# A change to a kernel

A Trainium2 kernel in raw Bass. Each change is traced through the code before it is run; then its result is given, and at the end why.

## The inputs

From the reference program:

~~~python
D_MODEL = 1024
BATCH = 1
SEQ = 2048
DEPTH = 1
DEC_BATCH = 8
DEC_SEQ = 4
PAST_LEN = 16384
PAGE_SIZE = 128
MIX_W = D_MODEL
H_GLA = 4
DV_GLA = MIX_W // 2 // H_GLA
DK_GLA = DV_GLA // 2
GLA_RANK = 16
GLA_TAU = 16.0
H_GDN = 4
DK_GDN = MIX_W // 2 // H_GDN
DV_GDN = DK_GDN
GDN_CONV_W = 4
D_FF = ((8 * D_MODEL // 3) + 127) // 128 * 128
FFN_CONV_W = 3
CHUNK = 32
EPS = 1e-6
GLA_QK = H_GLA * DK_GLA
GLA_V = H_GLA * DV_GLA
GDN_QK = H_GDN * DK_GDN
GDN_V = H_GDN * DV_GDN
GDN_CONV_C = 2 * GDN_QK + GDN_V
IN_SIZES = [GLA_QK, GLA_QK, GLA_V, GLA_V, GLA_RANK, GDN_CONV_C, GDN_V, H_GDN, H_GDN]
N_IN = sum(IN_SIZES)
IN_IDX = list(np.cumsum(IN_SIZES)[:-1].tolist())
kernel_name = "hymba_gla_gdn_convffn_step"
_drawn_inputs = setup_inputs
def setup_inputs(seed: int = 0) -> dict:
    key = jax.random.key(seed)
    ks = jax.random.split(key, 24)
    nrm = jax.random.normal
    f32 = jnp.float32
    dt_min, dt_max = 0.001, 0.1
    dt0 = jnp.exp(jax.random.uniform(ks[13], (DEPTH, H_GDN), f32) * (np.log(dt_max) - np.log(dt_min)) + np.log(dt_min))
    return {
        "x_prompt": nrm(ks[0], (BATCH, SEQ, D_MODEL), f32),
        "x_sample": nrm(ks[1], (DEC_BATCH, DEC_SEQ, D_MODEL), f32),
        "state_gla": 0.3 * nrm(ks[2], (DEPTH, DEC_BATCH, H_GLA, DK_GLA, DV_GLA), f32),
        "state_gdn": 0.1 * nrm(ks[3], (DEPTH, DEC_BATCH, H_GDN, DK_GDN, DV_GDN), f32),
        "state_gdn_conv": nrm(ks[4], (DEPTH, DEC_BATCH, GDN_CONV_W - 1, GDN_CONV_C), f32),
        "state_ffn_conv": nrm(ks[5], (DEPTH, DEC_BATCH, FFN_CONV_W - 1, 2 * D_FF), f32),
        "norm1_g": 1.0 + 0.02 * nrm(ks[6], (DEPTH, D_MODEL), f32),
        "w_in": nrm(ks[7], (DEPTH, D_MODEL, N_IN), f32) * D_MODEL ** -0.5,
        "gla_w_a2": nrm(ks[8], (DEPTH, GLA_RANK, GLA_QK), f32) * GLA_RANK ** -0.5,
        "gla_b_a": 0.1 * nrm(ks[9], (DEPTH, GLA_QK), f32),
        "gla_norm_g": 1.0 + 0.02 * nrm(ks[10], (DEPTH, DV_GLA), f32),
        "gdn_conv_w": nrm(ks[11], (DEPTH, GDN_CONV_W, GDN_CONV_C), f32) * GDN_CONV_W ** -0.5,
        "gdn_a_log": jnp.log(jax.random.uniform(ks[12], (DEPTH, H_GDN), f32, 1.0, 16.0)),
        "gdn_dt_bias": dt0 + jnp.log(-jnp.expm1(-dt0)),
        "gdn_norm_g": 1.0 + 0.02 * nrm(ks[14], (DEPTH, DV_GDN), f32),
        "w_out": nrm(ks[15], (DEPTH, MIX_W, D_MODEL), f32) * MIX_W ** -0.5,
        "norm2_g": 1.0 + 0.02 * nrm(ks[16], (DEPTH, D_MODEL), f32),
        "w_up": nrm(ks[17], (DEPTH, D_MODEL, 2 * D_FF), f32) * D_MODEL ** -0.5,
        "ffn_conv_w": nrm(ks[18], (DEPTH, FFN_CONV_W, 2 * D_FF), f32) * FFN_CONV_W ** -0.5,
        "w_down": nrm(ks[19], (DEPTH, D_FF, D_MODEL), f32) * D_FF ** -0.5,
        "norm_f_g": 1.0 + 0.02 * nrm(ks[20], (D_MODEL,), f32),
    }
def setup_inputs(seed=0):
    import zlib
    import numpy as np
    out = dict(_drawn_inputs(seed))
    spreads = {}
    factors = {'gla_norm_g': 6.229, 'gdn_norm_g': 7.196, 'norm2_g': 2.864, 'norm_f_g': 2.95}
    for name, (base, spread) in spreads.items():
        noise = np.random.default_rng([zlib.crc32(name.encode()), seed]).standard_normal(out[name].shape)
        drawn = base * np.exp(spread * noise) if base else spread * noise
        out[name] = __import__('jax').numpy.asarray(drawn.astype(out[name].dtype))
    for name, factor in factors.items():
        out[name] = (out[name] * factor).astype(out[name].dtype)
    return out
~~~

## The kernel

This version passes the check below. Parts that the changes do not touch are left out, as marked.

~~~python
import math
from contextlib import ExitStack
from functools import partial
from itertools import product as every
import concourse.bass as bass
from concourse import mybir
F32 = mybir.dt.float32
I32 = mybir.dt.int32
ALU = mybir.AluOpType
ACT = mybir.ActivationFunctionType
AX_X = mybir.AxisListType.X
D = 1024
T = 2048
NB, TS = 8, 4
S = NB * TS
C = 128
TILES = T // C
KT = D // C
H = 4
DKA, DV = 64, 128
RANK = 16
QKV = 3 * H * DV
CT = QKV // C
# ... lines 24 to 26 left out
GW = NIN // GROUPS
O_QA, O_VA, O_GA, O_LOW, O_QKV, O_Z, O_BETA, O_DEC = 0, 512, 1024, 1536, 1552, 3088, 3600, 3604
# ... lines 29 to 31 left out
NL = len(SPANS)
SAMPLE_LEVELS = [NL - 2, NL - 1]
E_LAST, E_ZERO = NL, NL + 1
LN_AND_EXP = "natural_log_exp_and_others"
NE = NL + 2
ROUND = 3
# ... lines 38 to 41 left out
UW = T // 4 + S // 2
YT = TILES + 1
A_MQ_GLA, A_MV_GLA, A_TAPS, A_WU, A_X = 9216, 10240, 10752, 11588, 14080
# ... lines 45 to 50 stand in the diff
    cwt = arena[:, A_TAPS:A_TAPS + 2 * FT * 19].rearrange("p (c r) -> p c r", r=19)
    return xb, wu, cwt
def sample_states(arena):
    return [arena[:, at:at + n * NB * DV].rearrange("p (h b v) -> p h b v", h=n, b=NB) for at, n in ((0, 2), (4096, H))]
def mixers(nc, arena, s_states_out, x_prompt, x_sample, x_t, state_gla, state_gdn, state_conv, norm1_g, w_in, w_a2, b_a,
           gla_g, conv_w, a_log, dt_bias, gdn_g, w_out, norm2_g, resid, hn_t,
           gla_p, gdn_p, conv_p, conv_s, w_up, ffn_taps):
    with ExitStack() as ctx:
        def sb(name, shape, dt=F32):
            return ctx.enter_context(nc.sbuf_tensor(name, shape, dt))
        bank = [ctx.enter_context(nc.psum_tensor(f"mixer_bank{i}", [C, 512], F32)) for i in range(8)]
        w = arena[:, :].rearrange("p (k n) -> p k n", k=KT)
        ident = sb("ident", [C, C])
# ... lines 64 to 68 left out
        cols_s = sb("cols_s", [C, NB, S])
# ... lines 70 to 76 left out
        alog = sb("alog", [C, H])
        dtb = sb("dtb", [C, H])
        expa = sb("expa", [C, H])
# ... lines 80 to 85 left out
        yn = xr
        hs = yo[:, :].rearrange("p (k i) -> p k i", k=KT)
# ... lines 88 to 100 left out
        ex = sb("ex", [C, NE, 2, C])
# ... lines 102 to 104 left out
        q0 = sb("q0", [C, 2, C])
# ... lines 106 to 111 left out
        tbeta, dabs, dexp, dln, drel, gg, gcol, gend, nbeta, hbeta, egcol, begcol, gdist, gdec = (
# ... lines 113 to 116 left out
        cv = sb("cv", [C, CT, C])
        th = sb("th", [C, CT, C])
        th_s = xc[:, :, :].rearrange("p k i -> p (k i)")[:, 0:CT * S].rearrange("p (c i) -> p c i", c=CT)
        egrow = sb("egrow", [C, H, C])
# ... lines 121 to 137 left out
        taps = [v.rearrange("p h v -> p (h v)") for v in (osq[0], osq[1], ug[:, :, :])]
# ... lines 139 to 146 left out
        hs_gla, hs_gdn = sample_states(arena)
        mq_gdn = after_w(8192, H * NB * S, H, NB, S)
        mq_gla = after_w(A_MQ_GLA, H * NB * S, H, NB, S)
        mkf_gdn = after_w(2048, H * NB * S, H, NB, S)
        mk_gdn = arena[:, 2048:3072].rearrange("p (b v) -> p b v", b=NB)
# ... lines 152 to 157 left out
        uu_s = ltm[:, 0, :]
        kh_s = kh[:, 0, :]
# ... lines 160 to 171 left out
        s_consts_loaded = sem("consts_loaded")
# ... lines 173 to 177 left out
        s_expa_made = sem("expa_made")
# ... lines 179 to 185 left out
        s_turned = sem("turned")
# ... lines 187 to 229 left out
        s_egrow_made = sem("egrow_made")
# ... lines 231 to 234 left out
        s_dmin_made = sem("dmin_made")
# ... lines 236 to 239 left out
        s_kh_made = sem("kh_made")
# ... lines 241 to 254 left out
        s_og_done = sem("og_done")
        s_sg_done = sem("sg_done")
        s_sg_new = sem("sg_new")
        s_hk_done = sem("hk_done")
# ... lines 259 to 262 left out
        s_od_done = sem("od_done")
        s_sd_done = sem("sd_done")
        s_sd_scaled = sem("sd_scaled")
        s_sd_new = sem("sd_new")
# ... lines 267 to 281 left out
        s_y_half_turned = sem("y_half_turned")
        s_hs_half = sem("hs_half")
        s_y_turned = sem("y_turned")
        s_hs_made = sem("hs_made")
# ... lines 286 to 288 left out
        s_st_loaded = sem("st_loaded")
        s_masked_qk = sem("masked_qk")
        s_masked_kf = sem("masked_kf")
        s_masked_k = sem("masked_k")
        s_sg_scaled = sem("sg_scaled")
# ... lines 294 to 296 left out
        s_hs_cleared = sem("hs_cleared")
# ... lines 298 to 301 left out
        s_held = sem("held")
        s_sides_cleared = sem("sides_cleared")
        s_mv_made = sem("mv_made")
# ... lines 305 to 311 left out
        def heads(b):
            return bank[b][:, :].rearrange("p (h i) -> p h i", h=H)
        def which(t):
            return t if isinstance(t, int) else None
        def strip(b, h):
            return bank[b][S * h:S * h + S, 0:DV]
# ... lines 318 to 327 left out
        def level_out(a, l, e, N):
            n = N // 2 if l < NL else N
            c0 = 128 * (a % ROUND) if l < NL else 256
# ... lines 331 to 343 left out
        def _(sp):
# ... lines 345 to 437 left out
            for g in range(2):
                for half, part, slot in X_PARTS:
                    c0 = 2 * N0 * g + N0 * part
# ... lines 441 to 456 left out
            sp.wait_ge(s_sg_new, TILES)
            sp.wait_ge(s_sd_new, TILES)
# ... lines 459 to 472 left out
            for i in range(4, 16):
# ... lines 474 to 478 left out
                    sp.wait_ge(s_states_stored, 16 * (H + 1))
# ... lines 480 to 490 stand in the diff
            sp.wait_ge(s_states_stored, 16 * (H + 1))
# ... lines 492 to 495 left out
        def _(gp):
            gp.memset(ident[:, :], 0.0).then_inc(s_ident_made, 1)
# ... lines 498 to 537 left out
            def mixer(t, n, sample, out):
# ... lines 539 to 555 left out
                for a, l in enumerate(inv):
# ... lines 557 to 562 left out
                    if not turned_later:
                        if a >= 2:
                            gp.wait_ge(s_dx_done, base + a - 1)
                            gp.sem_inc(s_held, 1)
# ... lines 567 to 571 left out
            gp.memset(mq_gla[:, :, :, :], 0.0).then_inc(s_hs_cleared, 1)
# ... lines 573 to 580 left out
            difference(b[T2], b[B22], b[T1]).then_inc(s_early_step, 1)
            difference(b[T3], b[B22], b[T3]).then_inc(s_early_step, 1)
# ... lines 583 to 588 stand in the diff
            def project(m, part, N):
                g, quarter = divmod(part, 4)
                if part == 0:
                    pe.wait_ge(s_hn_out, m)
                if quarter == 0:
# ... lines 594 to 601 left out
                    if g == 5 and m >= 3:
                        pe.wait_ge(s_hs_made, m - 2)
# ... lines 604 to 608 left out
            def project_sample(part):
# ... lines 610 to 618 left out
                for g in range(4):
                    c0 = (4 * r + g) * GW
# ... lines 621 to 636 left out
            def project_sample_out(first, last):
                for i in range(first, last):
# ... lines 639 to 645 left out
                    for half in range(2):
                        r = slice(S * (2 * e + half), S * (2 * e + half) + S)
                        x = pe.matmul(bank[0][r, 0:256], mixt[k // H][:, k % H, 0:S],
                                      chunk[:, 256 * half:256 * half + 256], start=(k == 0), stop=(k == KT - 1))
                    x.then_inc(s_wo_used, 1)
            def y_turn(t, N, half):
                if half == 0:
# ... lines 653 to 659 stand in the diff
                if t is not 0:
# ... lines 661 to 668 left out
            def mixer(t, n, sample, fill, turn_y, following):
# ... lines 670 to 673 left out
                pe.wait_ge(s_sd_new, t)
                for p in range(3):
                    if p == 2:
                        pe.wait_ge(s_mix_out, 2 * t)
                    for g in range(4):
                        c0 = O_QKV + (4 * p + g) * C
# ... lines 680 to 704 left out
                half = (len(levels) + 1) // 2
# ... lines 706 to 742 left out
                def gla_out():
# ... lines 744 to 746 left out
                    pe.wait_ge(s_sg_new, t)
# ... lines 748 to 752 left out
                    x.then_inc(s_og_done, 1)
                def sample_gla_out(part):
                    if part == 0:
                        pe.wait_ge(s_ked_out, n)
                        pe.wait_ge(s_gla_loaded, 16 * H)
                        pe.wait_ge(s_masked_qk, 1)
# ... lines 759 to 762 left out
                    if part == 3:
                        pe.wait_ge(s_va_copied, n)
                        pe.wait_ge(s_at_level, (NL + 1) * t + len(levels) + 1)
                        for h in range(H):
# ... lines 767 to 774 stand in the diff
                for h in range(H):
                    x = pe.transpose(heads(3)[0:N, h, :], cv[:, 4 + h, 0:N], ident[:, :])
# ... lines 777 to 781 left out
                for h in range(H):
# ... lines 783 to 789 stand in the diff
                    for h in range(H):
                        x = pe.matmul(heads(2)[:, h, :], cv[:, 4 + h, :], hgdn[:, h, :], start=True, stop=True)
                    x.then_inc(s_hk_done, 1)
# ... lines 793 to 798 left out
                def turn_mixed(g):
                    pe.wait_ge(s_o_gated, 2 * t + g + 1)
                    if not sample and g == 0:
                        pe.wait_ge(s_sg_new, n)
# ... lines 803 to 805 left out
                def block_products(a, l, out, left, right, r, N):
# ... lines 807 to 810 left out
                    for b in range(0, N, width):
                        k = slice(b, b + width)
# ... lines 813 to 818 stand in the diff
                        turn_mixed(0)
# ... lines 820 to 823 left out
                    for h in range(H):
                        if a:
                            x = block_products(a, l, heads(5)[0:N, h], ltm[0:N, h], xi[0:N, h], 0, N)
# ... lines 827 to 832 stand in the diff
                        x.then_inc(s_xi_turned, 1)
                    if a == 1 and not sample:
                        turn_y(0)
# ... lines 836 to 863 left out
                    if a == 1 and not sample:
                        turn_y(1)
                        fill(24, 25)
                    if a or sample:
                        fill(23 + 2 * a, 24 + 2 * a)
# ... lines 869 to 884 stand in the diff
                for h in range(H):
                    x = pe.matmul(strip(2, h) if sample else heads(2)[:, h, :], xit[0:N, h, 0:N], vb[0:N, h, :],
                                  start=True, stop=True)
                x.then_inc(s_u_done, 1)
                fill(37, 38)
# ... lines 890 to 904 stand in the diff
                    turn_mixed(0)
# ... lines 906 to 919 left out
                x.then_inc(s_od_done, 1)
                fill(38, 40)
                if not sample:
# ... lines 923 to 949 stand in the diff
            for part in range(PARTS):
# ... lines 951 to 967 left out
            def fills(t, m, banks_free):
                def fill(i, j):
                    for part in range(i, j):
                        if part < 16 and part % 2 == 0:
                            if t is not None:
                                project_out(t, part // 2, C, banks_free)
                        elif m is not None:
                            (project_sample if m > TILES else partial(project, m, N=C))\
                                (part=part // 2 if part < 16 else part - 8)
                return fill
            def turn_y(t):
                def turn(half):
                    if t < TILES - 1:
                        pe.wait_ge(s_proj_out, GROUPS * (t + 1) + 3 + half)
                        y_turn(t, C, half)
                    elif half == 1:
                        pe.wait_ge(s_proj_out, GROUPS * (t + 1) + 8)
                        y_turn(t, C, 0)
                        y_turn(t, C, 1)
                return turn
# ... lines 988 to 1003 left out
        def _(act):
# ... lines 1005 to 1038 left out
            def mixer(t, n, sample, out, fill, front):
# ... lines 1040 to 1118 left out
                act.activation(tq[:, :, 0:N], cv[:, :, 0:N], ACT.Tanh, scale=0.5).then_inc(s_conv_tanh, 1)
                act.wait_ge(s_dmin_made, n)
                act.activation(dtt[0:N, :, 0:N], dtt[0:N, :, 0:N], ACT.Exp).then_inc(s_dtt_made, 1)
# ... lines 1122 to 1128 left out
                act.copy(ked[0:N, :], bank[6][0:N, 256:512]).then_inc(s_ked_out, 1)
# ... lines 1130 to 1136 left out
                def norm_k():
                    act.wait_ge(s_k_turned, n)
                    act.activation(ksq[0:N, :, :], heads(3)[0:N, :, :], ACT.Square).then_inc(s_k_squared, 1)
                    act.wait_ge(s_k_summed, n)
                    act.activation(kln[0:N, :], kss[0:N, :], ACT.Ln, bias=eps4[0:N, :]).then_inc(s_k_lned, 1)
                    act.wait_ge(s_k_lned, n)
                    act.wait_ge(s_beta_scaled, 2 * t)
                    act.activation(krr[0:N, :], kln[0:N, :], ACT.Exp, scale=-1.0)
# ... lines 1145 to 1152 stand in the diff
                    y_scaled(t, C)
                def inverse_rms(g, front):
                    act.wait_ge(s_o_summed, 2 * t + g + 1)
                    act.activation(o_lnm[0:N, g, :], o_ss[0:N, g, :], ACT.Ln, scale=1.0 / DV,
                                   bias=(eps, epsq)[g][0:N, :])\
                        .then_inc(s_o_lned, 1)
                    if front:
                        front(1)
                    act.wait_ge(s_o_lned, 2 * t + g + 1)
                    act.activation(o_rs[0:N, g, :], o_lnm[0:N, g, :], ACT.Exp, scale=-0.5)\
                        .then_inc(s_o_rsed, 1)
# ... lines 1164 to 1170 left out
                if not sample:
                    act.wait_ge(s_og_done, n)
# ... lines 1173 to 1178 left out
                for g in range(4, GROUPS - 1):
                    fill(g)
                if sample:
# ... lines 1182 to 1194 stand in the diff
                                   scale=gcols[:, g:g + 1])\
                        .then_inc(s_mix_out, 1)
                act.wait_ge(s_u_done, n)
                act.wait_ge(s_od_done, t)
                if sample:
# ... lines 1200 to 1202 left out
                    act.copy(uu_s, bank[2][:, 0:DV]).then_inc(s_us_out, 1)
# ... lines 1204 to 1206 left out
                act.wait_ge(s_od_done, n)
# ... lines 1208 to 1212 left out
                    act.wait_ge(s_masked_k, 1)
# ... lines 1214 to 1224 stand in the diff
            front_norm(2, C, range(3))
            def fills(n, m):
                def fill(g):
                    if g == 0:
                        act.wait_ge(s_turned, 5 * n)
                    if g == 1:
                        act.wait_ge(s_va_copied, n)
                    if g == 2:
                        act.wait_ge(s_gates_silu, 2 * n)
                    if g == 7:
                        act.wait_ge(s_d_rel, n)
                        act.wait_ge(s_gates_tanh, 3 * n)
                    evacuate(m, g, C)
                return fill
            def last_fill(g):
# ... lines 1240 to 1251 left out
                for i in range(4):
                    r, c0 = slice(S * i, S * i + S), (first + i) * GW
# ... lines 1254 to 1256 left out
            for t in range(1, TILES - 1):
                mixer(t, t + 1, False, True, fills(t + 1, t + 2),
                      lambda step, later=t + 3: front_norm(later, C, (step,)))
# ... lines 1260 to 1266 left out
        def _(dve):
# ... lines 1268 to 1272 left out
            def evacuate_out(t, e, N):
                dve.wait_ge(s_wo_used, 16 * (t - 1) + (16 if which(t) == YT else 8 * (e + 1)))
                if e == 0:
                    dve.wait_ge(s_hs_stored, 16 * t)
                    dve.wait_ge(s_xr_loaded, 16 * t)
                dve.sem_inc(s_held, 1)
                if which(t) == YT:
                    for half in range(2):
                        cols = slice(e * 512 + half * 256, e * 512 + half * 256 + 256)
                        r = S * (2 * e + half)
                        x = dve.tensor_tensor(yo[0:S, cols], bank[0][r:r + S, 0:256], xr[0:S, cols], ALU.add)
                    x.then_inc(s_out_out, 1)
                    return
                cols = slice(e * 512, e * 512 + 512)
                dve.tensor_tensor(yo[0:N, cols], bank[e if which(t) == TILES else 0][0:N, :], xr[0:N, cols], ALU.add)\
                    .then_inc(s_out_out, 1)
            def keep_y_half(t, N, b):
# ... lines 1290 to 1296 stand in the diff
                keep_y_half(t, N, 0)
                keep_y_half(t, N, 1)
            def mixer(t, n, sample, out, front):
# ... lines 1300 to 1305 left out
                dve.sem_inc(s_held, 1)
# ... lines 1307 to 1311 left out
                def turn_levels(first, last):
                    for a, l in list(enumerate(levels + [NL]))[first:last]:
                        dve.wait_ge(s_at_done, ROUNDS * t + a // ROUND + 1)
                        dve.wait_ge(s_at_level, (NL + 1) * t + a)
                        dve.sem_inc(s_held, 1)
# ... lines 1317 to 1406 left out
                half = (len(levels) + 1) // 2
# ... lines 1408 to 1440 left out
                dve.wait_ge(s_egrow_made, n)
# ... lines 1442 to 1446 left out
                x.then_inc(s_dmin_made, 1)
# ... lines 1448 to 1456 left out
                if sample:
                    turn_levels(0, len(levels))
                    evacuate_out(t, 0, C)
# ... lines 1460 to 1465 stand in the diff
                    .then_inc(s_lt_made, 1)
                dve.wait_ge(s_k_squared, n)
                dve.wait_ge(s_k_lned, t)
                dve.tensor_reduce(kss[0:N, :], ksq[0:N, :, :], AX_X, ALU.add).then_inc(s_k_summed, 1)
                dve.wait_ge(s_qk_done, n)
                dve.wait_ge(s_dti_made, n)
# ... lines 1472 to 1483 stand in the diff
                        .then_inc(s_kh_made, 1)
# ... lines 1485 to 1491 left out
                dve.tensor_tensor(vb[0:N, :, :], heads(4)[0:N, :, :],
                                  hbeta[0:N, :].unsqueeze(2).to_broadcast([N, H, DV]), ALU.mult)\
                    .then_inc(s_vb_made, 1)
# ... lines 1495 to 1512 stand in the diff
                        r = slice(64 * (h % 2), 64 * (h % 2) + 64)
                        x = dve.scalar_tensor_tensor(out=hgla[r, h, :], in0=hgla[r, h, :],
                                                     scalar=ex[r, E_ZERO, h // 2, C - 1:C],
                                                     in1=heads(7)[r, h, :], op0=ALU.mult, op1=ALU.add)
                    x.then_inc(s_sg_new, 1)
                def subtract_known():
                    dve.wait_ge(s_hk_done, n)
                    dve.wait_ge(s_beg_made, n)
                    dve.wait_ge(s_vb_made, n)
                    for h in range(H):
                        x = dve.scalar_tensor_tensor(out=vb[0:N, h, :],
                                                     in0=strip(2, h) if sample else heads(2)[0:N, h, :],
# ... lines 1525 to 1530 stand in the diff
                def gate_out(g):
# ... lines 1532 to 1541 left out
                for a, l in enumerate(reversed(levels)):
# ... lines 1543 to 1546 left out
                    if a == 0 and not sample:
                        dve.wait_ge(s_kh_made, n)
# ... lines 1549 to 1558 left out
                    if a == 0:
                        dve.wait_ge(s_p_out, NL * t + 1)
# ... lines 1561 to 1567 stand in the diff
                            keep_y_half(t, C, 0)
                    if a == NL - 1:
# ... lines 1570 to 1601 left out
                if sample:
                    dve.wait_ge(s_qg_made, n)
                    for h in range(H):
# ... lines 1605 to 1637 stand in the diff
                                      egrow[:, :, C - 1:C].to_broadcast([C, H, DV]), ALU.mult)\
                        .then_inc(s_sd_scaled, 1)
                dve.wait_ge(s_o_squared, 2 * n)
                dve.tensor_reduce(o_ss[0:N, 1, :], osq[1][0:N, :, :], AX_X, ALU.add).then_inc(s_od_summed, 1)
                dve.wait_ge(s_od_summed, n)
                dve.wait_ge(s_q_summed, n)
                dve.scalar_tensor_tensor(out=o_ss[0:N, 1, :], in0=qss[0:N, :], scalar=EPS * DV * DV,
                                         in1=o_ss[0:N, 1, :], op0=ALU.mult, op1=ALU.add).then_inc(s_o_summed, 1)
                if not sample:
                    dve.wait_ge(s_sd_scaled, n)
                    dve.wait_ge(s_sd_done, n)
                    dve.tensor_tensor(hgdn[:, :, :], hgdn[:, :, :], heads(4), ALU.add)\
                        .then_inc(s_sd_new, 1)
# ... lines 1651 to 1663 stand in the diff
                    add_gdn(1)
            for v, x in ((one, 1.0), (eps, EPS), (eps4, 4 * EPS), (epsq, 4 * EPS * EPS * DV)):
# ... lines 1666 to 1692 left out
def mlp(nc, arena, s_states_out, w_up, w_down, norm_f_g, resid, hn_t, y_p, y_s, ffn_p, ffn_s,
        gla_s, gdn_s):
    with ExitStack() as ctx:
        def sb(name, shape, dt=F32):
            return ctx.enter_context(nc.sbuf_tensor(name, shape, dt))
# ... lines 1698 to 1707 left out
        bank = [ctx.enter_context(nc.psum_tensor(f"mlp_bank{i}", [C, 512], F32)) for i in range(8)]
# ... lines 1709 to 1717 left out
        ident = arena[:, A_WU + 2 * KT * C:A_WU + 2 * KT * C + C]
# ... lines 1719 to 1727 left out
        cv = [sb(f"mcv{e}", [C, UW]) for e in range(2)]
# ... lines 1729 to 1735 left out
        def sem(name):
            return ctx.enter_context(nc.semaphore(name))
# ... lines 1738 to 1815 left out
        def _(sp):
            def x_blocks(ps):
# ... lines 1818 to 1820 left out
                for g in range(G):
                    for half, part, slot in X_PARTS:
                        c0 = t0 + 2 * N * g + N * part
# ... lines 1824 to 1836 left out
            def start(ps):
                if ps:
                    sp.wait_ge(s_y_stored, 16 * 8)
                    sp.wait_ge(s_parts_cleared, 1)
                for b in range(4):
                    rows = slice(ps * T // 2 + b // 2 * 512, ps * T // 2 + b // 2 * 512 + 512)
                    cols = slice(b % 2 * 512, b % 2 * 512 + 512)
                    sp.dma_start(acc[:, 1 + b, :, :], resid[rows, cols].rearrange("(t p) d -> p t d", p=C))\
                        .then_inc(s_acc_loaded, 16)
                if ps:
                    for e in range(2):
                        sp.dma_start(y_parts[64 * e:64 * e + S, :], resid[T:T + S, e * 512:e * 512 + 512])\
                            .then_inc(s_acc_loaded, 16)
# ... lines 1850 to 2021 left out
            def pair(ps, i, p):
                up(ps, 2 * i if isinstance(i, int) else pe.snap(2 * i), 0, lambda: down(ps, i - 1, 1 - p, 0, 0, 2))
                down(ps, i - 1, 1 - p, 0, 2, 14)
                up(ps, 2 * i + 1 if isinstance(i, int) else pe.snap(2 * i + 1), 1,
                   lambda: down(ps, i - 1, 1 - p, 1, 0, 2))
                down(ps, i - 1, 1 - p, 1, 2, 14)
# ... lines 2028 to 2133 left out
        def _(gp):
# ... lines 2135 to 2138 left out
            def x_sums(ps):
                _, G, N, _, _ = PASSES[ps]
                gp.wait_ge(s_act_made, J0[ps])
                for g in range(G):
# ... lines 2143 to 2145 left out
                    step = 3 * g
# ... lines 2147 to 2161 left out
            def weight_sums(ps, f, p):
                gp.wait_ge(s_wu_loaded[p], 16 * (f + p) + 16 * FT * ps)
                if two_before(ps, f) is not 0:
                    gp.wait_ge(s_m3, two_before(ps, f))
                sums(gp, p, s_ws_step, 3 * (FT * ps + f - 1), s_ws_made)
            def taps(ps, f, p):
                if two_before(ps, f) is not 0:
                    gp.wait_ge(s_act_made, two_before(ps, f))
                    gp.wait_ge(s_tails_kept, FT * ps + f - 1)
                F = FT * ps + f
                gp.sem_inc(s_gp_held_mlp, 1)
                gp.tensor_copy(cf[p][:, 0:1, :], cwt[:, bass.ds(f, 1), :])
                gp.tensor_copy(cf[p][:, 1:2, :], cwt[:, bass.ds(f + FT, 1), :]).then_inc(s_cf_made, 1)
                gp.wait_ge(s_cf_made, 2 * F + 1)
                gp.sem_inc(s_gp_held_mlp, 1)
                for e in range(2):
                    if ps:
                        gp.tensor_copy(raw[p][e][:, 0:2].unsqueeze(1), halo[:, e, bass.ds(f, 1), :])
                    x = gp.tensor_copy(raws[p][e][:, :, 0:2], cf[p][:, e, 3:19].rearrange("p (b r) -> p b r", b=NB))
                x.then_inc(s_cf_made, 1)
            def keep(ps, f, p):
# ... lines 2183 to 2205 left out
            def start(ps):
                if ps:
                    gp.wait_ge(s_combined, 21 * ps)
                for m in (1, 6, 7):
                    x = gp.memset(acc[:, m - 1, :, :], 0.0)
                x.then_inc(s_acc_step, 1)
                gp.wait_ge(s_acc_loaded, 64 + 96 * ps)
                gp.wait_ge(s_acc_step, ps + 1)
                for q in range(4):
                    x = gp.tensor_tensor(acc[:, 2, q, :], acc[:, 2, q, :], acc[:, 4, q, :], ALU.subtract)
                x.then_inc(s_acc_ready, 1)
            def step(ps, f, p):
                if not fixed(f, 1):
                    taps(ps, f, p)
                if not fixed(f, FT) or f < FT - 1:
                    weight_sums(ps, f + 1, 1 - p)
                keep(ps, f, p)
            def pair(ps, i):
                f = 2 * i if isinstance(i, int) else gp.snap(2 * i)
                step(ps, f, 0)
                step(ps, f + 1 if isinstance(i, int) else gp.snap(2 * i + 1), 1)
            gp.memset(ident[:, :], 0.0).then_inc(s_ident_made, 1)
# ... lines 2228 to 2233 left out
            gp.tensor_tensor(fold[:, :, :], halves[:, :, 0, :], halves[:, :, 1, :], ALU.add).then_inc(s_fold_made, 1)
            for ps in range(2):
                taps(ps, 0, 0)
                if ps:
                    weight_sums(ps, 0, 0)
                    x_sums(ps)
                else:
# ... lines 2241 to 2248 stand in the diff
        @block.vector
        def _(dve):
            def add(ps, f, p, g, between=(), behind=()):
                N = PASSES[ps][2]
                J = group(ps, f, g)
                c0 = 2 + 2 * N * g
# ... lines 2255 to 2257 left out
                dve.tensor_tensor(v, v, p_bank[:, 0:N], ALU.add).then_inc(s_p_added, 1)
# ... lines 2259 to 2263 left out
                dve.tensor_tensor(v, v, q_bank[:, 0:N], ALU.add).then_inc(s_q1_added, 1)
# ... lines 2265 to 2269 left out
                dve.tensor_tensor(v, v, q_bank[:, 0:N], ALU.add).then_inc(s_q2_added, 1)
            def act_parts(ps, i, p):
                lo, hi = slice(0, 512), slice(512, 1024)
                step = 5 * (10 * ps + i)
                a0, a1 = act_[2 * p], act_[2 * p + 1]
                dve.wait_ge(s_act_made, group(ps, 2 * i + 1, PASSES[ps][1]))
                dve.tensor_tensor(act_sums[:, 0, :], a0[:, hi], a1[:, hi], ALU.add).then_inc(s_sums_step, 1)
                dve.wait_ge(s_sums_step, step + 1)
# ... lines 2278 to 2281 left out
            def weight_parts(ps, i):
                lo, hi = slice(0, 512), slice(512, 1024)
                step = 5 * (10 * ps + i) + 3
# ... lines 2285 to 2296 left out
            def conv(ps, f, p, g, a, i):
                _, G, N, _, _ = PASSES[ps]
                J = group(ps, f, g)
                c0 = 2 * N * g
# ... lines 2301 to 2408 left out
            def pair(ps, i, p):
                act_part, (first, second) = (partial(act_parts, ps, i - 1, 1 - p),), weight_parts(ps, i - 1)
                last = up(ps, i, p, 0, (((), act_part), (first, second)))
                if fixed(i, 2):
                    dve.wait_ge(s_acc_ready, ps + 1)
                down(ps, i - 1, 0)
                last()
                closing = fixed(i, PAIRS) and i == PAIRS - 1
                last = up(ps, i, p, 1, combine_parts(ps) if closing else ())
                down(ps, i - 1, 1)
                last()
# ... lines 2420 to 2435 left out
def hybrid_layer(nc, x_prompt, x_sample, x_t, state_gla, state_gdn, state_gdn_conv,
# ... lines 2437 to 2442 left out
    with nc.sbuf_tensor("arena", [C, KT * NIN], F32) as arena, nc.semaphore("states_out") as s_states_out:
# ... lines 2444 to 2484 left out
~~~

## The check

Each version is built for the chip and then run in the instruction-level simulator with its race detector on. The run must end, and the outputs must be finite and agree with the reference within bounds. A version can fail by a data race, a semaphore race, a deadlock, NaN or inf, wrong values, a read of memory that it has not written, or a refusal by the build. The simulator fills memory that was never written with NaN and refuses most reads of bytes that still belong to an earlier tile.

## Change 1, to the kernel above

~~~diff
--- before.py
+++ after.py
@@ -45,6 +45,8 @@
 B11, B21, B22, T1, T2, T3, T4 = range(7)
 X_PARTS = ((0, 0, B11), (1, 0, B21), (0, 1, T3), (1, 1, B22))
 N0 = 256
+GLA_SUMS = (4, 6, 1, 7)
+GDN_SUMS = ((2, 4, 6, 7), (3, 5, 1, 2))
 def early(arena):
     xb = arena[:, A_X:A_X + 7 * 4 * 528].rearrange("p (b k n) -> p b k n", b=7, k=4)
     wu = arena[:, A_WU:A_WU + 2 * KT * C].rearrange("p (e k c) -> p e k c", e=2, k=KT)
@@ -480,11 +482,11 @@
                 sample_wo(i, wo_s[i - 4], s_wos_loaded)
             out_stores(t, slice((t - 1) * C, t * C), slice((t - 1) * C, t * C), C,
                        lambda: sp.dma_start(xr[0:S, :], x_sample).then_inc(s_xr_loaded, 16))
-            sp.wait_ge(s_sg_new, TILES + H)
             sp.wait_ge(s_out_out, 2 * YT)
             sp.dma_start(resid[T:T + S, :], yo[0:S, :]).then_inc(s_resid_stored, 16)
             sp.wait_ge(s_hs_made, YT)
             sp.dma_start(hn_out[:, :, T:T + S], hs[:, :, 0:S]).then_inc(s_states_out, 16)
+            sp.wait_ge(s_sg_new, TILES + H)
             sp.wait_ge(s_sd_new, TILES + 2 * H)
             sp.wait_ge(s_resid_stored, 16 * YT)
             sp.wait_ge(s_hs_stored, 16 * (TILES + 1))
@@ -583,6 +585,19 @@
             gp.wait_ge(s_early_step, 3)
             difference(b[T4], b[B21], b[T2]).then_inc(s_early_made, 1)
             mixer(TILES, TILES + 1, True, True)
+            gp.wait_ge(s_og_done, TILES + 1)
+            gp.sem_inc(s_held, 1)
+            for g in range(2):
+                eb = ex[:, E_ZERO, g, 0:S].rearrange("p (b i) -> p b i", b=NB)[:, :, TS - 1:TS]
+                x = gp.tensor_tensor(hs_gla[:, g, :, :], hs_gla[:, g, :, :],
+                                     eb.to_broadcast([C, NB, DV]), ALU.mult)
+            x.then_inc(s_sg_scaled, 1)
+            gp.wait_ge(s_od_done, TILES + 1)
+            gp.sem_inc(s_held, 1)
+            for h in range(H):
+                eb = egrow[:, h, 0:S].rearrange("p (b i) -> p b i", b=NB)[:, :, TS - 1:TS]
+                gp.tensor_tensor(hs_gdn[:, h, :, :], hs_gdn[:, h, :, :],
+                                 eb.to_broadcast([C, NB, DV]), ALU.mult).then_inc(s_sd_scaled, 1)
             gp.wait_ge(s_early_x[1], 64)
         @block.tensor
         def _(pe):
@@ -653,7 +668,8 @@
                     pe.wait_ge(s_yn_made, t)
                 for k in range(4):
                     c0 = (4 * half + k) * C
-                    x = pe.transpose(heads(half)[:, k, 0:N], yn[0:N, c0:c0 + C], ident[0:N, 0:N])
+                    out = heads(0)[:, k, 64 * half:64 * half + S] if N == S else heads(half)[:, k, 0:N]
+                    x = pe.transpose(out, yn[0:N, c0:c0 + C], ident[0:N, 0:N])
                 x.then_inc((s_y_half_turned, s_y_turned)[half], 1)
             def turn_heads(t, N):
                 pe.wait_ge(s_proj_out, GROUPS * t + 4)
@@ -767,8 +783,8 @@
                             x = pe.matmul(strip(6, h), at[0:S, h % 2, h // 2, 0:S], va[0:S, h, :],
                                           start=False, stop=True)
                         x.then_inc(s_og_done, 1)
-                fill(*((12, 13) if sample else (20, 21)))
                 if not sample:
+                    fill(20, 21)
                     gla_out()
                 pe.wait_ge(s_q_squared, n)
                 pe.wait_ge(s_at_level, (NL + 1) * t + len(levels) + 1)
@@ -783,7 +799,7 @@
                     x = pe.matmul(heads(7)[0:N, h, 0:N], cv[:, 4 + h, 0:N], cv[:, h, 0:N],
                                   start=True, stop=True)
                 x.then_inc(s_qk_done, 1)
-                fill(*((13, 16) if sample else (21, 22)))
+                fill(*((12, 16) if sample else (21, 22)))
                 if not sample:
                     pe.wait_ge(s_dmin_made, n)
                     pe.wait_ge(s_egrow_made, n)
@@ -813,6 +829,15 @@
                         x = pe.matmul(packed(out[k, b // 2:(b + width) // 2], l), left[:, k], blocks(right[:, k], l, r),
                                       start=True, stop=True)
                     return x
+                def sample_known():
+                    pe.wait_ge(s_egrow_made, n)
+                    pe.wait_ge(s_dmin_made, n)
+                    pe.wait_ge(s_masked_kf, 1)
+                    pe.wait_ge(s_st_loaded, 16 * H)
+                    for b, h in every(range(NB), range(H)):
+                        x = pe.matmul(strip(2, h), mkf_gdn[:, h, b, :], hs_gdn[:, h, b, :],
+                                      start=(b == 0), stop=(b == NB - 1))
+                    x.then_inc(s_hk_done, 1)
                 for a, l in enumerate(reversed(levels)):
                     new = pp[a % 2]
                     if a == 5:
@@ -827,6 +852,8 @@
                         else:
                             x = pe.transpose(heads(5)[0:N, h, 0:N], ltm[0:N, h, 0:N], ident[0:N, 0:N])
                     x.then_inc(s_p_done, 1)
+                    if a == 0 and sample:
+                        sample_known()
                     if a == NL - 1:
                         for h in range(H):
                             x = pe.transpose(heads(4)[0:N, h, 0:N], xi[0:N, h, 0:N], ident[0:N, 0:N])
@@ -869,16 +896,6 @@
                     if sample:
                         sample_gla_out(2 * a + 1)
                 inv_done = NL * t + len(levels)
-                if sample:
-                    pe.wait_ge(s_egrow_made, n)
-                    pe.wait_ge(s_dmin_made, n)
-                    pe.wait_ge(s_masked_kf, 1)
-                    pe.wait_ge(s_st_loaded, 16 * H)
-                    for b, h in every(range(NB), range(H)):
-                        x = pe.matmul(strip(2, h), mkf_gdn[:, h, b, :], hs_gdn[:, h, b, :],
-                                      start=(b == 0), stop=(b == NB - 1))
-                    x.then_inc(s_hk_done, 1)
-                    turn_y()
                 fill(36, 37)
                 pe.wait_ge(s_xit_new, inv_done)
                 pe.wait_ge(s_rhs_made, n)
@@ -890,15 +907,15 @@
                 def add_gla(first, last):
                     for pos in range(first, last):
                         g, q = divmod(pos, 2)
-                        if pos >= 2:
-                            pe.wait_ge(s_sg_new, TILES + pos - 1)
                         for e in range(2):
                             h = 2 * g + e
                             part = (mv_gla[3 + q] if h == 3 else mv_gla[h][:, 4 * q:4 * q + 4, :])
-                            x = pe.matmul(bank[(1, 5, 1, 4)[pos]][64 * e:64 * e + 64, :],
+                            x = pe.matmul(bank[GLA_SUMS[pos]][64 * e:64 * e + 64, :],
                                           ked[0:S, g * C + 64 * e:g * C + 64 * e + 64], part, start=True, stop=True)
                         x.then_inc(s_sg_done, 1)
                 if sample:
+                    turn_y()
+                    pe.wait_ge(s_kh_made, n)
                     pe.wait_ge(s_mq_made, 1)
                     for b, h in every(range(NB), range(H)):
                         pe.matmul(strip(3, h), mq_gdn[:, h, b, :], hs_gdn[:, h, b, :], start=(b == 0), stop=False)
@@ -923,27 +940,27 @@
                     following()
                     turn_mixed(1)
                     return
-                pe.wait_ge(s_mv_made, 1)
-                pe.wait_ge(s_hs_made, TILES)
-                add_gla(0, 2)
                 def add_gdn(q):
                     for b, h in every(range(4), range(H)):
                         r = slice(S * h, S * h + S)
-                        x = pe.matmul(heads((2, 4, 6, 7)[h])[:, b, :], mk_gdn[r, 4 * q + b, :], uu_s[r, :],
+                        x = pe.matmul(heads(GDN_SUMS[q][h])[:, b, :], mk_gdn[r, 4 * q + b, :], uu_s[r, :],
                                       start=True, stop=True)
                     x.then_inc(s_sd_done, 1)
+                pe.wait_ge(s_mv_made, 1)
+                add_gla(0, 1)
+                pe.wait_ge(s_hs_made, TILES)
                 pe.wait_ge(s_mix_out, 2 * t + 1)
                 project_sample_out(0, 8)
-                add_gla(2, 4)
-                pe.wait_ge(s_sg_new, TILES + 2)
                 turn_mixed(1)
+                add_gla(1, 2)
                 pe.wait_ge(s_mix_out, 2 * n)
                 project_sample_out(8, 16)
+                add_gla(2, 4)
                 pe.wait_ge(s_masked_k, 1)
                 pe.wait_ge(s_us_out, 1)
                 pe.wait_ge(s_sg_new, TILES + 4)
                 add_gdn(0)
-                pe.wait_ge(s_sd_new, TILES + H)
+                pe.wait_ge(s_sd_new, TILES + 1)
                 add_gdn(1)
             pe.wait_ge(s_ident_made, 2)
             pe.wait_ge(s_at_cleared, 1)
@@ -1145,8 +1162,8 @@
                     act.activation(krs[0:N, :], kln[0:N, :], ACT.Exp, scale=-0.5).then_inc(s_k_rsed, 1)
                 if sample:
                     act.wait_ge(s_tap, 4 * n)
+                    norm_k()
                     mask_values(((0, 0, 0, NB), (3, 3, 0, 4), (3, 4, 4, 4))).then_inc(s_mv_made, 1)
-                    norm_k()
                     y_square(t, C)
                     y_log(t, C)
                     y_root(t, C)
@@ -1182,13 +1199,13 @@
                     act.wait_ge(s_og_done, n)
                     act.wait_ge(s_mix_turned, 2 * t)
                     square_out(0)
-                    inverse_rms(0, None)
                     act.wait_ge(s_kh_made, n)
                     act.wait_ge(s_rows_copied, 1)
                     act.wait_ge(s_hk_done, n)
                     for b in range(NB):
                         x = act.activation(mk_gdn[:, b, :], kh_s, ACT.Identity, scale=rows_s[:, b:b + 1])
                     x.then_inc(s_masked_k, 1)
+                    inverse_rms(0, None)
                 def keep_mixed(g):
                     act.wait_ge(s_mix_turned, 2 * t + g + 1)
                     act.activation(mixt[g][:, :, 0:N], heads(7 - 2 * g)[:, :, 0:N], ACT.Identity,
@@ -1214,11 +1231,11 @@
                 keep_mixed(1)
             act.wait_ge(s_at_cleared, 1)
             front_norm(1, C, range(3))
-            act.wait_ge(s_consts_loaded, 7 * 16)
-            act.activation(expa[:, :], alog[:, :], ACT.Exp).then_inc(s_expa_made, 1)
             for g in range(GROUPS):
                 evacuate(1, g, C)
                 if g == 1:
+                    act.wait_ge(s_consts_loaded, 7 * 16)
+                    act.activation(expa[:, :], alog[:, :], ACT.Exp).then_inc(s_expa_made, 1)
                     for p in range(3):
                         act.wait_ge(s_cw_turned, p + 1)
                         act.copy(cw[:, 4 * p:4 * p + 4, :], heads(5 + p)[:, :, 0:28]).then_inc(s_cw_out, 1)
@@ -1290,7 +1307,8 @@
                 if b == 0:
                     dve.wait_ge(s_resid_stored, 16 * t)
                 dve.wait_ge((s_y_half_turned, s_y_turned)[b], t)
-                dve.tensor_tensor(hs[:, 4 * b:4 * b + 4, 0:N], heads(b)[:, :, 0:N],
+                turned = heads(0)[:, :, 64 * b:64 * b + S] if N == S else heads(b)[:, :, 0:N]
+                dve.tensor_tensor(hs[:, 4 * b:4 * b + 4, 0:N], turned,
                                   g2[:, 4 * b:4 * b + 4].unsqueeze(2).to_broadcast([C, 4, N]), ALU.mult)\
                     .then_inc((s_hs_half, s_hs_made)[b], 1)
             def keep_y(t, N):
@@ -1460,6 +1478,17 @@
                 turn_levels(len(levels) if sample else 6, NL + 1)
                 dve.wait_ge(s_q_squared, n)
                 dve.tensor_reduce(qss[0:N, :], qsq[0:N, :, :], AX_X, ALU.add).then_inc(s_q_summed, 1)
+                if sample:
+                    dve.wait_ge(s_hs_cleared, 1)
+                    for h in range(H):
+                        r = slice(64 * (h % 2), 64 * (h % 2) + 64)
+                        x = dve.tensor_tensor(mq_gla[r, h, :, :], cols_s[r, :, :],
+                                              q0[r, h // 2, 0:S].unsqueeze(1).to_broadcast([64, NB, S]), ALU.mult)
+                    x.then_inc(s_masked_qk, 1)
+                    for h in range(H):
+                        x = dve.tensor_tensor(mkf_gdn[:, h, :, :], cols_s[:, :, :],
+                                              cv[:, 4 + h, 0:S].unsqueeze(1).to_broadcast([C, NB, S]), ALU.mult)
+                    x.then_inc(s_masked_kf, 1)
                 dve.wait_ge(s_kk_done, n)
                 dve.wait_ge(s_ltm_made, NL * t)
                 dve.tensor_tensor(lt[0:N, :, 0:N], heads(5)[0:N, :, 0:N], dtt[0:N, :, 0:N], ALU.mult)\
@@ -1472,12 +1501,7 @@
                 dve.tensor_tensor(ab[0:N, :, 0:N], heads(7)[0:N, :, 0:N], dti[0:N, :, 0:N], ALU.mult)\
                     .then_inc(s_ab_made, 1)
                 dve.wait_ge(s_eg_made, n)
-                if sample:
-                    for h in range(H):
-                        x = dve.tensor_scalar(kh_s[S * h:S * h + S, :], heads(3)[0:S, h, :], gdec[0:S, h:h + 1], None,
-                                              ALU.mult)
-                    x.then_inc(s_kh_made, 1)
-                else:
+                if not sample:
                     dve.wait_ge(s_sd_done, t)
                     dve.tensor_tensor(kh[0:N, :, :], heads(3)[0:N, :, :],
                                       gdec[0:N, :].unsqueeze(2).to_broadcast([N, H, DV]), ALU.mult)\
@@ -1495,18 +1519,6 @@
                 dve.wait_ge(s_egrow_made, n)
                 dve.tensor_tensor(cv[:, 0:4, 0:N], cv[:, 0:4, 0:N], egrow[:, :, 0:N], ALU.mult)\
                     .then_inc(s_qg_made, 1)
-                if sample:
-                    dve.wait_ge(s_hs_cleared, 1)
-                    for h in range(H):
-                        r = slice(64 * (h % 2), 64 * (h % 2) + 64)
-                        x = dve.tensor_tensor(mq_gla[r, h, :, :], cols_s[r, :, :],
-                                              q0[r, h // 2, 0:S].unsqueeze(1).to_broadcast([64, NB, S]), ALU.mult)
-                    x.then_inc(s_masked_qk, 1)
-                    for h in range(H):
-                        x = dve.tensor_tensor(mkf_gdn[:, h, :, :], cols_s[:, :, :],
-                                              cv[:, 4 + h, 0:S].unsqueeze(1).to_broadcast([C, NB, S]), ALU.mult)
-                    x.then_inc(s_masked_kf, 1)
-                    evacuate_out(t, 1, C)
                 def keep_gla():
                     dve.wait_ge(s_sg_done, n)
                     for h in range(H):
@@ -1525,6 +1537,11 @@
                                                      scalar=begcol[0:N, h:h + 1], in1=vb[0:N, h, :],
                                                      op0=ALU.mult, op1=ALU.add)
                     x.then_inc(s_rhs_made, 1)
+                def sample_keys():
+                    for h in range(H):
+                        x = dve.tensor_scalar(kh_s[S * h:S * h + S, :], heads(3)[0:S, h, :], gdec[0:S, h:h + 1], None,
+                                              ALU.mult)
+                    x.then_inc(s_kh_made, 1)
                 def sum_squares():
                     dve.wait_ge(s_o_squared, 2 * t + 1)
                     dve.tensor_reduce(o_ss[0:N, 0, :], osq[0][0:N, :, :], AX_X, ALU.add).then_inc(s_o_summed, 1)
@@ -1561,7 +1578,11 @@
                         dve.wait_ge(s_pp_cleared, (NL - 1) * t + 1)
                         dve.tensor_tensor(xi[0:N, :, 0:N], unit, new, ALU.add)\
                             .then_inc(s_xi_new, 1)
-                        if not sample:
+                        if sample:
+                            evacuate_out(t, 1, C)
+                            sample_keys()
+                            subtract_known()
+                        else:
                             keep_gla()
                     if a == 1 and out and not sample:
                         if not last_prompt:
@@ -1605,33 +1626,23 @@
                         x = dve.tensor_tensor(mq_gdn[:, h, :, :], cols_s[:, :, :],
                                               cv[:, h, 0:S].unsqueeze(1).to_broadcast([C, NB, S]), ALU.mult)
                     x.then_inc(s_mq_made, 1)
-                    subtract_known()
                     sum_squares()
                     gate_out(0)
                     keep_y(t, C)
-                    for g in range(2):
-                        eb = ex[:, E_ZERO, g, 0:S].rearrange("p (b i) -> p b i", b=NB)[:, :, TS - 1:TS]
-                        x = dve.tensor_tensor(hs_gla[:, g, :, :], hs_gla[:, g, :, :],
-                                              eb.to_broadcast([C, NB, DV]), ALU.mult)
-                    x.then_inc(s_sg_scaled, 1)
-                    dve.wait_ge(s_sg_scaled, 1)
                 def add_gla(first, last):
                     for pos in range(first, last):
                         g, q = divmod(pos, 2)
+                        dve.wait_ge(s_sg_scaled, 1)
                         dve.wait_ge(s_sg_done, TILES + pos + 1)
                         dve.tensor_tensor(hs_gla[:, g, 4 * q:4 * q + 4, :], hs_gla[:, g, 4 * q:4 * q + 4, :],
-                                          heads((1, 5, 1, 4)[pos]), ALU.add).then_inc(s_sg_new, 1)
-                def scale_gdn(h):
-                    eb = egrow[:, h, 0:S].rearrange("p (b i) -> p b i", b=NB)[:, :, TS - 1:TS]
-                    dve.tensor_tensor(hs_gdn[:, h, :, :], hs_gdn[:, h, :, :],
-                                      eb.to_broadcast([C, NB, DV]), ALU.mult).then_inc(s_sd_scaled, 1)
+                                          heads(GLA_SUMS[pos]), ALU.add).then_inc(s_sg_new, 1)
                 def add_gdn(q):
                     dve.wait_ge(s_sd_done, TILES + q + 1)
                     for h in range(H):
                         dve.tensor_tensor(hs_gdn[:, h, 4 * q:4 * q + 4, :], hs_gdn[:, h, 4 * q:4 * q + 4, :],
-                                          heads((2, 4, 6, 7)[h]), ALU.add).then_inc(s_sd_new, 1)
+                                          heads(GDN_SUMS[q][h]), ALU.add).then_inc(s_sd_new, 1)
                 if sample:
-                    add_gla(0, 2)
+                    add_gla(0, 1)
                 if not sample:
                     dve.wait_ge(s_od_done, n)
                     dve.tensor_tensor(hgdn[:, :, :], hgdn[:, :, :],
@@ -1651,13 +1662,10 @@
                 gate_out(1)
                 front()
                 if sample:
-                    add_gla(2, 4)
-                    dve.wait_ge(s_od_done, n)
-                    for h in range(3):
-                        scale_gdn(h)
+                    add_gla(1, 2)
                     evacuate_out(n, 0, S)
                     evacuate_out(n, 1, S)
-                    scale_gdn(3)
+                    add_gla(2, 4)
                     dve.wait_ge(s_sd_scaled, TILES + H)
                     add_gdn(0)
                     keep_y(n, S)
@@ -2241,8 +2249,15 @@
                     first_x_sums()
                 step(ps, 0, 0)
                 step(ps, 1, 1)
-                start(ps)
-                pair(ps, 1)
+                taps(ps, 2, 0)
+                if ps:
+                    start(ps)
+                    weight_sums(ps, 3, 1)
+                else:
+                    weight_sums(ps, 3, 1)
+                    start(ps)
+                keep(ps, 2, 0)
+                step(ps, 3, 1)
                 for i in range(2, PAIRS - 1):
                     pair(ps, i)
                 pair(ps, PAIRS - 1)
~~~

### Trace

1. The hunks, in order.
- a. New `GLA_SUMS = (4, 6, 1, 7)` and `GDN_SUMS = ((2, 4, 6, 7), (3, 5, 1, 2))`: PSUM banks.
- b. SP: `s_sg_new >= TILES + H` moves below the `resid` and `hn_out` stores.
- c. GpSimd takes over the scaling of `hs_gla` and `hs_gdn`; waits `s_og_done`, `s_od_done`; increments `s_sg_scaled`, `s_sd_scaled`.
- d. PE `y_turn` and DVE `keep_y_half`: for `N == S` both halves use bank 0.
- e. PE sample fills: (12,13) and (13,16) become (12,16).
- f. `sample_known` (bank 2) moves into round a == 0; `turn_y()` moves behind `s_u_done`; new wait `s_kh_made`.
- g. PE `add_gla` loses its `s_sg_new` waits; the tail is reordered; `add_gdn(1)` waits `s_sd_new >= TILES + 1`.
- h. ACT: `norm_k`, `inverse_rms(0)` and `expa` change places.
- i. DVE: masks earlier; `sample_keys`, `subtract_known`, `evacuate_out(t, 1, C)` into round 0; tail reordered.
- j. MLP GpSimd: `pair(ps, 1)` unrolled around `start(ps)`.

2. GpSimd scaling (c). The sample mixer has t = 16, n = 17. All operands are SBUF, so the engine is allowed them. `s_og_done >= 17` and `s_od_done >= 17` come from the matmul groups that read the states. Is the read of `hs_gdn` in `sample_known` covered? It precedes the `s_od_done` matmul, and the Trainium skill, TensorE: Matmul & The Clock Gate, states that matmuls complete in program order. `s_sd_scaled` reaches 16 + 4 = 20, which is `TILES + H`, the DVE wait. `s_sg_scaled` reaches 1 and DVE `add_gla` waits for 1. Whether GpSimd sees the ACT write of `ex` rests on waits in left-out lines.

3. Counts on `s_sg_new`. Four DVE additions give 17 to 20. PE waits `TILES + 4` = 20 before `add_gdn(0)`. DVE issues `add_gla(2, 4)` after `evacuate_out(n, 1, S)`, which needs `project_sample_out(8, 16)`; PE issues that before its own `add_gla(2, 4)`. No cycle forms in these lines, and SP's moved wait for 20 still stands before its end.

4. GLA banks, by position.
- pos 0, bank 4: PE waits only `s_mv_made`. Bank 4 was read for `vb` before `s_vb_made`, which precedes `s_rhs_made`, waited by PE. Other uses of bank 4 in the inverse rounds are left out.
- pos 1, bank 6: issued after `turn_mixed(1)`, which waits `s_o_gated >= 34`; the strips of bank 6 were consumed for gate 33.
- pos 2, bank 1: the last printed reader is `keep_y(t, C)`, and PE waits `s_hs_made >= 16`.
- pos 3, bank 7: read by `keep_mixed(0)`, closed by `s_mix_out >= 33`.
Four distinct banks make the removed `s_sg_new` waits unnecessary among the positions themselves.

5. GDN banks. `add_gdn(0)` writes 2, 4, 6, 7 after `s_us_out >= 1` (bank 2) and `s_sg_new >= 20` (4, 6, 7). `add_gdn(1)` writes 3, 5, 1, 2. DVE reads bank 2 at h = 0, the first increment past 16, so `s_sd_new >= 17` is the matching count. Bank 5 is closed by `s_mix_out >= 34`, bank 1 by `s_sg_new >= 20`, bank 3 by gate 34 behind `turn_mixed(1)`. DVE meanwhile reads 4, 6, 7, disjoint from the writes.

6. `y_turn` with N = S = 32. Half 0 writes `heads(0)[:, k, 0:32]`, bank columns 128k to 128k+31; half 1 writes columns 128k+64 to 128k+95, k = 0..3. Both cover all 128 partitions of bank 0. DVE:
`dve.wait_ge((s_y_half_turned, s_y_turned)[b], t)`
With b = 0 DVE reads bank 0 once half 0 completes. Does anything hold PE's half 1 back? The printed function has only `pe.wait_ge(s_yn_made, t)` under `half == 0`; half 1 has no wait on `s_hs_half`, since it wrote bank 1 before the change. DVE's b = 0 read does not wait `s_y_turned`. The call site for tile 17 is left out; the printed pattern is `y_turn(t, C, 0)` then `y_turn(t, C, 1)`, and the diff adds no wait near it.

7. Is an overlap in one bank at disjoint columns harmful? The Trainium skill, PSUM — Partial Sum Buffer, states that a TensorE write and a VectorE read on one bank and quadrant collide even at disjoint columns, and that readers then get wrong data. Taken alone, step 6 leaves such a pair.

8. Step 6 looked only at the waits inside `keep_y_half`; DVE's earlier waits matter too. DVE calls `add_gdn(0)` and then `keep_y(n, S)`, and `add_gdn(0)` waits `s_sd_done >= 17`. If the sample `y_turn` calls came before PE's `add_gdn(0)`, that wait would cover both halves. In the printed tail, from `s_mv_made` to `add_gdn(1)`, no `y_turn` appears. `yn` for tile 17 needs `evacuate_out(n, 1, S)`, hence `project_sample_out(8, 16)`, so the turn can only follow the mixer, after `add_gdn(1)`. No DVE wait before `keep_y(n, S)` therefore covers half 1. The pair stays unordered: PE writes of half 1 against the DVE read of half 0, bank 0.

9. `sample_known` in round 0. It waits `s_masked_kf`, which DVE now raises right after `s_q_summed`, before any inverse round, so no cycle shows. The four strips lie in different quadrants of bank 2, each with its own `start`. The writer of the final `cv[:, 4 + h]` and its wait are left out, so the earlier read in the masks cannot be closed from print.

10. `sample_keys` reads `gdec` after `dve.wait_ge(s_eg_made, n)`, still in place, and writes `kh_s`. PE's new `s_kh_made >= 17` keeps the bank 3 strips from overwriting the transposed keys. `subtract_known` keeps its three waits. ACT waits `s_kh_made` and `s_hk_done` before `mk_gdn`; `inverse_rms(0)` now follows, and DVE raises `s_kh_made` before `gate_out(0)`.

11. `turn_y()` now follows the `s_u_done` matmuls; it needs `s_yn_made >= 16`, fed by `evacuate_out(t, 1, C)` in DVE round 0, whose `s_wo_used` comes from `fill(12, 16)` issued earlier on PE. The parts 12 to 15 are unchanged in number. `expa` keeps its wait and increment.

12. MLP (j). `pair(ps, 1)` was taps 2, weight_sums 3, keep 2, step 3. The same calls remain with parities 0, 1, 0, 1; only `start` slides behind `taps(ps, 2, 0)`, and for ps = 0 also behind `weight_sums(ps, 3, 1)`. That waits on `s_act_made` for f = 0, and DVE waits `s_acc_ready` only in `pair` i = 2. `weight_sums(0, 3, 1)` needs `s_m3` of f = 1, reached without `acc`.

13. Weighing. Counts and bank reassignments close on printed waits. One access pair stays open: bank 0 in the sample turn, with no semaphore between the second half's transposes and the first half's DVE read, on any schedule. The columns are disjoint, so the verdict depends on the detector treating it as a bank conflict, which the check lists among data races. It comes at the end of the mixer phase; an earlier race in steps 4 or 9 would be of the same kind. The forecast is a data race on PSUM bank 0.

Verdict before the run: it fails with a data race (chance of passing: 36 in 100).

### Result

The version failed with a data race.

~~~text
PsumBankConflict: PSUM bank conflict (core 0): DVE READ(mixer_bank0) and the earlier PE WRITE(mixer_bank0) both use PSUM bank 0, partitions 0-31, and nothing orders them: the earlier instruction is PE instruction #8539 and engine DVE is only synchronized with PE instructions through #8535.
Prior Instruction I-11569 :  PE Matmult out=[dt.float32@mixer_bank0_set+448:[[512, 128], [1, 32]]] in=[dt.float32@ident_set:[[128, 32], [1, 32]], dt.float32@xr_set+896:[[1024, 32], [1, 128]]] start_tensor_calc=True stop_tensor_calc=True is_transpose=True tile_size=(32, 128) tile_position=(0, 0)  update:S[y_turned]++1
Current Instruction I-19183 : DVE TensorTensor wait:S[y_half_turned]>=17 out=[dt.float32@yo_set:[[1024, 128], [128, 4], [1, 32]]] in=[dt.float32@mixer_bank0_set:[[512, 128], [128, 4], [1, 32]], dt.float32@g2_set:[[8, 128], [1, 4], [0, 32]]] op=AluOpType.mult  update:S[hs_half]++1
~~~

## Trying a fix

Steps 6 to 8 found this fault. PE #8539 ends half 1 of the tile 17 turn in `mixer_bank0`; the DVE read of half 0 waits only `y_half_turned` >= 17, reaching #8535. The shared bank needs `s_y_turned` before that first read; separate columns cannot supply ordering.

~~~diff
--- before.py
+++ after.py
@@ -1308,4 +1308,6 @@
                     dve.wait_ge(s_resid_stored, 16 * t)
                 dve.wait_ge((s_y_half_turned, s_y_turned)[b], t)
+                if N == S and b == 0:
+                    dve.wait_ge(s_y_turned, t)
                 turned = heads(0)[:, :, 64 * b:64 * b + S] if N == S else heads(b)[:, :, 0:N]
                 dve.tensor_tensor(hs[:, 4 * b:4 * b + 4, 0:N], turned,
~~~

The added wait for `s_y_turned` >= 17 follows the second half's last transpose, so both DVE reads come after both groups of bank 0 writes. Half 1 waits for no `s_hs_half` in `y_turn`, so no cycle is visible, and no count changes. Bank 1 stays free of the turn. The remaining risk is a fault hidden behind this one, in the last state additions or the reordered MLP start; a pass is more likely than not. Chance of passing: 84 in 100.

The patched version passed the check.

The run confirms that waiting for both turned halves closes the reported pair; it does not prove the other hunks one by one, and the patched version was not run on a chip. The patch cures the fault, giving up the overlap of the first half's scaling with the second half's transposes. "Waits only" holds for waits on PE: `dve.wait_ge(s_resid_stored, 16 * t)` also precedes that read. "Needs `s_y_turned` before that first read" is too strict: a wait of PE for `s_hs_half` before the second half's transposes would order the same pair the other way round. That order was not run.

## Why change 1 failed

The deciding rule is in the Trainium skill, PSUM — Partial Sum Buffer: a TensorE write and a VectorE read in one bank and quadrant must not overlap in time, even at disjoint columns. Before the change `heads(half)` put the halves in separate banks, so waiting for one half was enough.

A chip would be harmed when the two overlap: that page reports `PSUM_COLLISION` (status 1004) and mostly wrong read data. This kernel on a chip: not run.

The trace in hindsight. Steps 6 to 8 decided it and hold. One side remark in step 12 is likely false: it places DVE's wait on `s_acc_ready` in `pair` i = 2. The definition of `fixed` is left out, but `fixed(i, PAIRS) and i == PAIRS - 1` could never hold if it tested equality. Its uses read as a static index below the bound, so `fixed(i, 2)` likely selects a pair below 2. The patched version keeps these lines and passes, so the slip did not touch the verdict.

Step 8 inferred the left-out call site of the tile 17 turn; the message confirms that no earlier DVE wait covers half 1. Steps 2, 4 and 9 left doubts on left-out lines (`ex`, bank 4, `cv[:, 4 + h]`). The patched version keeps those lines, so the check found no race there; that settles nothing for a chip. Step 13's doubt is settled: the detector counts disjoint columns of one bank as a conflict. Two remarks in step 13 are false: the check names a data race but does not list a bank conflict, and the bank reassignments do not all close on printed waits, since step 4 leaves other uses of bank 4 on left-out lines. Neither carries the verdict.

To carry over. When a change packs two PE outputs that had separate PSUM banks into one bank, check that each read by another engine is ordered against every PE write into the same bank and quadrant, not only against the write of its own columns. Either the reader waits for the write, or the later write waits for the read.
